# A change to a kernel

A Trainium2 kernel in Tile for eight cores. Each change is traced through the code before it is run; then its result is given, and at the end why.

## The inputs

From the reference program:

~~~python
D_MODEL = 1024
BATCH = 1
SEQ = 512
DEPTH = 2
DEC_BATCH = 1
DEC_SEQ = 512
PAST_LEN = 128
N_MIXERS = 2
EXPAND = 2
D_INNER = EXPAND * D_MODEL
N_HEADS = 8
DA_HEAD_DIM = D_INNER // (2 * N_HEADS)
DA_V_DIM = 2 * DA_HEAD_DIM
DA_QK_WIDTH = 2 * N_HEADS * DA_HEAD_DIM
DA_IN = 2 * DA_QK_WIDTH + 2 * D_INNER
ROPE_THETA = 10000.0
Q_BLOCK = 128
RET_QK_DIM = D_MODEL // N_HEADS
RET_V_DIM = D_INNER // N_HEADS
RET_QK_WIDTH = N_HEADS * RET_QK_DIM
RET_IN = 2 * RET_QK_WIDTH + 2 * D_INNER
RET_CHUNK = 128
RET_ROT_BASE = 10000.0
N_ATTN_LAYERS = (DEPTH + 1) // 2
N_RET_LAYERS = DEPTH // 2
NORM_EPS = 1e-6
SUBLN_EPS = 1e-5
kernel_name = "diffattn_retnet_bidir_encoder"
_drawn_inputs = setup_float32
def setup_float32(seed: int = 0) -> dict:
    key = jax.random.key(0)
    ks = jax.random.split(key, 16)
    f32 = jnp.float32
    base_decay = jnp.log(-jnp.log1p(-(2.0 ** (-5.0 - jnp.arange(N_HEADS, dtype=f32)))))
    return {
        "x_prompt": jax.random.normal(ks[0], (BATCH, SEQ, D_MODEL), f32),
        "x_sample": jax.random.normal(ks[1], (DEC_BATCH, DEC_SEQ, D_MODEL), f32),
        "norm_g": 1.0 + 0.02 * jax.random.normal(ks[2], (DEPTH, D_MODEL), f32),
        "da_w_in": jax.random.normal(ks[3], (N_ATTN_LAYERS, D_MODEL, DA_IN), f32) * D_MODEL ** -0.5,
        "da_lambda_q1": 0.1 * jax.random.normal(ks[4], (N_ATTN_LAYERS, DA_HEAD_DIM), f32),
        "da_lambda_k1": 0.1 * jax.random.normal(ks[5], (N_ATTN_LAYERS, DA_HEAD_DIM), f32),
        "da_lambda_q2": 0.1 * jax.random.normal(ks[6], (N_ATTN_LAYERS, DA_HEAD_DIM), f32),
        "da_lambda_k2": 0.1 * jax.random.normal(ks[7], (N_ATTN_LAYERS, DA_HEAD_DIM), f32),
        "da_subln_g": 1.0 + 0.02 * jax.random.normal(ks[8], (N_ATTN_LAYERS, DA_V_DIM), f32),
        "da_w_out": jax.random.normal(ks[9], (N_ATTN_LAYERS, D_INNER, D_MODEL), f32) * D_INNER ** -0.5,
        "ret_w_in": jax.random.normal(ks[10], (N_RET_LAYERS, D_MODEL, RET_IN), f32) * D_MODEL ** -0.5,
        "ret_decay_fwd": base_decay[None] + 0.1 * jax.random.normal(ks[11], (N_RET_LAYERS, N_HEADS), f32),
        "ret_decay_bwd": base_decay[None] + 0.1 * jax.random.normal(ks[12], (N_RET_LAYERS, N_HEADS), f32),
        "ret_subln_g": 1.0 + 0.02 * jax.random.normal(ks[13], (N_RET_LAYERS, RET_V_DIM), f32),
        "ret_w_out": jax.random.normal(ks[14], (N_RET_LAYERS, D_INNER, D_MODEL), f32) * D_INNER ** -0.5,
        "final_norm_g": 1.0 + 0.02 * jax.random.normal(ks[15], (D_MODEL,), f32),
    }
def setup_float32(seed=0):
    import zlib
    import numpy as np
    out = dict(_drawn_inputs(seed))
    spreads = {}
    factors = {'da_lambda_q1': 6.61, 'da_subln_g': 5.263, 'ret_subln_g': 5.626, 'final_norm_g': 2.862}
    for name, (base, spread) in spreads.items():
        noise = np.random.default_rng([zlib.crc32(name.encode()), seed]).standard_normal(out[name].shape)
        drawn = base * np.exp(spread * noise) if base else spread * noise
        out[name] = __import__('jax').numpy.asarray(drawn.astype(out[name].dtype))
    for name, factor in factors.items():
        out[name] = (out[name] * factor).astype(out[name].dtype)
    return out
def setup_inputs():
    return {k: jnp.asarray(v).astype(jnp.bfloat16) for k, v in setup_float32(0).items()}
~~~

## The kernel

This version passes the check below. Parts that the changes do not touch are left out, as marked.

~~~python
import math
import numpy as np
# ... lines 3 to 8 stand in the diff
ALU = mybir.AluOpType
AX = mybir.AxisListType
GROUPS = [list(range(8))]
S = 512
HD = 128
NORM_EPS = 1e-6
SUBLN_EPS = 1e-5
NA = 5
# ... lines 17 to 19 left out
def _tables():
    pos = np.arange(S, dtype=np.float32)
    inv0 = (10000.0 ** (-np.arange(0, HD, 2, dtype=np.float32) / HD)).astype(np.float32)
    inv1 = (1.0 / (10000.0 ** np.linspace(0.0, 1.0, HD // 2, dtype=np.float32))).astype(np.float32)
    out = []
    for inv in (inv0, inv1):
        ang = inv[:, None] * pos[None, :]
        c, s = np.cos(ang), np.sin(ang)
        out.append(np.concatenate([c, c], 0))
# ... lines 29 to 57 stand in the diff
        self.bufs, self.tasks, self.release, self.bias = bufs, {}, {}, 0.0
    def add(self, name, eng, dur, fn, deps=(), acq=(), rel=(), at=0.0, prio=0.0, use=()):
        assert name not in self.tasks, name
        self.tasks[name] = (fn, list(deps))
    def emit(self):
        names, done = list(self.tasks), set()
        assert sorted(ORDER) == list(range(len(names)))
        for i in ORDER:
            fn, deps = self.tasks[names[i]]
            assert done.issuperset(deps), names[i]
            fn()
            done.add(names[i])
def kernel(tc, ins, outs):
    nc = tc.nc
    from contextlib import ExitStack
    with ExitStack() as ctx:
        const = ctx.enter_context(tc.sbuf_pool(name="const", bufs=1))
        wts = ctx.enter_context(tc.sbuf_pool(name="wts", bufs=1))
        act = ctx.enter_context(tc.sbuf_pool(name="act", bufs=1))
        wk = ctx.enter_context(tc.sbuf_pool(name="wk", bufs=2))
        ps = ctx.enter_context(tc.psum_pool(name="ps", bufs=1))
        ctx.enter_context(tc.manual_schedule())
        xs = [act.tile([128, 512], BF, name=f"x{s}") for s in range(2)]
        early = wts.tile([128, 16384], BF, name="early", tag="wo2")
        xt = early[:, 0:4096].rearrange("p (i c) -> p i c", i=4)
        hTa = wts.tile([128, NA, 512], BF, name="hTa", tag="w2vg")
        hTb = wts.tile([128, 8 - NA, 512], BF, name="hTb", tag="w2qk")
# ... lines 85 to 95 left out
        pid = nc.sync.partition_id()
# ... lines 97 to 99 left out
        w1 = wts.tile([128, 8, 1024], BF, name="w1")
# ... lines 101 to 122 left out
        gf = const.tile([128, 512], BF, name="gf")
        gf4 = const.tile([128, 256], BF, name="gf4")
# ... lines 125 to 133 left out
        W = {}
# ... lines 135 to 142 left out
        def loads_a(trigger):
# ... lines 144 to 151 left out
            W["w2qk"] = wts.tile([128, 8, 256], BF, name="w2qk", tag="w2qk")
            W["w2vg"] = wts.tile([128, 8, 512], BF, name="w2vg", tag="w2vg")
# ... lines 154 to 166 left out
        def loads_b(trigger, part):
            if part == 0:
                W["wo2"] = wts.tile([128, 16, 1024], BF, name="wo2", tag="wo2")
# ... lines 170 to 174 left out
        P = Plan(dict(s=4, mm=2, t=2, pre=4, rt1=2, rt2=2, e=2, a=2, og=4, th=2, xn=2))
# ... lines 176 to 181 left out
        gT = const.tile([128, 2, 8], BF, name="gT")
        gT32 = const.tile([128, 8], F32, name="gT32")
# ... lines 184 to 189 left out
        G = {}
# ... lines 191 to 212 left out
        def f():
            z = ps.tile([128, 512], F32, name="z", tag="s", bufs=P.bufs["s"])
            for i in range(6):
                nc.tensor.matmul(z[:], zeros[:, 0:128], zeros[:], start=True, stop=True)
        P.add("warm", "PE", 2.6, f, at=0.4, acq=[("s", "z")], rel=["z"], prio=90)
        def f():
            gp = t_slot()[:, 0:16]
            nc.tensor.transpose(gp, grow[:], ident[0:16, 0:16])
            G["gp"] = gp
        P.add("gp", "PE", 0.1, f, at=2.6, acq=[("t", "gp")], prio=60)
        def f():
            nc.vector.tensor_copy(gT[:].rearrange("p l k -> p (l k)"), G["gp"])
        P.add("gT", "DVE", 0.08, f, ["gp"])
        def f():
            nc.vector.tensor_copy(gT32[:], G["gp"][:, 0:8])
# ... lines 228 to 237 left out
        def f():
            lexp = const.tile([128, 2], F32, name="lexp")
            nc.scalar.activation(lexp[:], G["lsum"][:], AF.Exp)
            G["lexp"] = lexp
        P.add("lam1", "ACT", 0.1, f, ["lam0"])
        def f():
            lexp = G["lexp"]
            nc.vector.tensor_scalar(nlam[:], lexp[:, 1:2], lexp[:, 0:1], -LAMBDA_INIT, ALU.subtract, ALU.add)
        P.add("lam", "DVE", 0.13, f, ["lam1"])
        for i in range(2):
            for two in range(2):
                def f(i=i, two=two):
                    nc.gpsimd.tensor_copy(
                        w2p[:, :, i, two, :],
                        W["w2qk"][:, :, i * 128:(i + 1) * 128].rearrange("p k (j two) -> p k two j", two=2)[:, :, two, :])
                P.add(f"w2p{i}{two}", "POOL", 0.55, f, ["ld_w2qk"])
# ... lines 254 to 256 left out
        def f():
            nc.gpsimd.iota(it, [[1, 896]], base=-384, channel_multiplier=-1, allow_small_or_imprecise_dtypes=True)
        P.add("iota", "POOL", 0.85, f, at=4.0, prio=-50)
        def f():
            dexp = const.tile([128, 2], F32, name="dexp")
            nc.scalar.activation(dexp[:], dec[:], AF.Exp)
            G["dexp"] = dexp
        P.add("dexp", "ACT", 0.1, f, at=18.0)
        def f():
            dneg = const.tile([128, 1], F32, name="dneg")
            nc.vector.tensor_scalar(dneg[:], G["dexp"][:, 0:1], -1.0, None, ALU.mult)
            nc.vector.tensor_scalar(dp, it, 0.0, dneg[:], ALU.max, ALU.mult)
        P.add("dp0", "DVE", 0.7, f, ["dexp", "iota"], at=24.0)
        def f():
            nc.vector.tensor_scalar(it, it, 0.0, G["dexp"][:, 1:2], ALU.min, ALU.mult)
        P.add("dp1", "DVE", 0.6, f, ["dp0"])
        def f():
            nc.gpsimd.tensor_tensor(dp, dp, it, ALU.add)
        P.add("dp2", "POOL", 2.0, f, ["dp1"], at=24.0)
        def f():
            kbias = const.tile([128, 1], F32, name="kbias")
            nc.vector.memset(kbias[:], -0.5 * math.log(HD))
            nc.scalar.activation(dtab[:], dp, AF.Exp, bias=kbias[:])
        P.add("dtab", "ACT", 1.0, f, ["dp2"])
        def none():
            pass
        def loading(name, dep, durs, at=0.0):
            prev = [dep] if dep else []
            for i, d in enumerate(durs):
                n = name if i == len(durs) - 1 else f"{name}.{i}"
# ... lines 287 to 292 stand in the diff
                cm = tc.collective(replica_groups=GROUPS, shared_outs=bufs, sems=len(parts), stream=stream)
                G[group] = (cm, cm.__enter__(), bufs)
            P.add(f"{group}_open", "POOL", 0.1, f, list(open_deps) + last)
            P.add(f"{group}_rdy", "NET", 0.05, none, [f"{group}_open"])
            P.add(f"{group}_rdx", "X", 0.8, none, [f"{group}_rdy"])
# ... lines 298 to 303 stand in the diff
                    if p.get("follow"):
                        p["follow"](cc.last_trigger)
                k = p["name"]
                P.add(f"{k}_send", "POOL", 0.15, f, list(p["deps"]) + [f"{group}_rdx"])
                P.add(f"{k}_wire", "NET", p["wire"], none, [f"{k}_send"])
                P.add(k, "X", 0.5, none, [f"{k}_wire"])
            def f():
                G[group][0].__exit__(None, None, None)
            P.add(f"{group}_close", "POOL", 0.01, f, [p["name"] + "_send" for p in parts])
# ... lines 313 to 317 left out
        for i in range(4):
            at = (4.2, 3.4, 5.0, 5.6)[i]
            for part, lo, hi, tag in (("a", 0, NA, "s"), ("b", NA, 8, "mm")):
                def f(i=i, part=part, lo=lo, hi=hi, tag=tag):
                    tp = ps.tile([128, hi - lo, 128], BF, name="xtp", tag=tag, bufs=P.bufs[tag])
                    for k in range(lo, hi):
# ... lines 324 to 338 stand in the diff
                if i < 3:
                    nc.scalar.activation(sq[:], xt[:, i, :], AF.Square, accum_out=acc)
                else:
                    nc.vector.scalar_tensor_tensor(sq[:], xt[:, i, :], 1.0, xt[:, i, :], ALU.mult, ALU.mult,
                                                   accum_out=acc)
            P.add(f"xss{i}", "ACT" if i < 3 else "DVE", 1.1, f, [], at=at, prio=-20)
        def f():
            nc.vector.tensor_scalar(xms[:], dss[:], 1.0 / 1024, NORM_EPS, ALU.mult, ALU.add)
        P.add("xms", "DVE", 0.07, f, [f"xss{i}" for i in range(4)])
        def f():
            rsqrt(xr[:, 0, :], xms[:])
        P.add("xpow", "POOL", 1.0, f, ["xms"])
        def f():
            nc.vector.scalar_tensor_tensor(xr[:, 2, :], xms[:], 1.0 / 16, xr[:, 0, :], ALU.mult, ALU.mult)
            nc.vector.tensor_scalar(xr[:, 3, :], xms[:], SUBLN_EPS, None, ALU.mult)
        P.add("xr23", "DVE", 0.14, f, ["xpow"])
        def f():
            nc.vector.tensor_scalar(xr[:, 1, :], xr[:, 0, :], 0.5, None, ALU.mult)
        P.add("xr1", "DVE", 0.07, f, ["xpow"])
        diag = act.tile([128, 4, 128], F32, name="diag", tag="aT0")
        def f():
            for i in range(4):
                nc.vector.tensor_scalar(diag[:, i, :], ident32[:], xr[:, 0, i:i + 1], None, ALU.mult)
        P.add("diag", "DVE", 0.8, f, ["xpow"])
        def f():
            rb = ps.tile([128, 512], F32, name="rb", tag="s", bufs=4)
            for i in range(4):
                nc.tensor.matmul(rb[:, i * 128:(i + 1) * 128], ones[:], diag[:, i, :], start=True, stop=True)
            G["rb"] = rb
        P.add("rb", "PE", 1.0, f, ["diag"], acq=[("s", "rb")])
        def f():
            nc.vector.tensor_tensor(tabr[:], tab[:, 0:2, :], G["rb"][:].unsqueeze(1).to_broadcast([128, 2, 512]), ALU.mult)
        P.add("tabr", "DVE", 1.15, f, ["rb"], rel=["rb"], at=10.5)
        def hk(l, s, k):
            if l == 0 and s == 0:
                return hTa[:, k, :] if k < NA else hTb[:, k - NA, :]
            return st[s]["hT"][:, k, :]
        def rstd_tasks(k, src, deps, at=0.0, pm=0, width=512, use=()):
            def f():
                sq = wk.tile([128, width], BF, name=f"sq{width}")
                G["ss" + k] = wk.tile([128, 1], F32, name="ss")
                nc.scalar.activation(sq[:], src(), AF.Square, accum_out=G["ss" + k][:])
            P.add("ss" + k, "ACT", 0.1 + width / 930, f, deps, at=at, use=use)
            def f():
                mp = ps.tile([128, 1], F32, name="mp", tag="t", bufs=2)[:]
                nc.tensor.matmul(mp, pair[:, pm, :], G["ss" + k][:], start=True, stop=True)
                G["mp" + k] = mp
            P.add("mp" + k, "PE", 0.05, f, ["ss" + k], acq=[("t", "mp" + k)])
            def f():
                G["ms" + k] = wk.tile([128, 1], F32, name="ms")
                nc.vector.tensor_scalar(G["ms" + k][:], G["mp" + k], 1.0 / 1024, NORM_EPS, ALU.mult, ALU.add)
            P.add("ms" + k, "DVE", 0.07, f, ["mp" + k], rel=["mp" + k])
            def f():
                G["r" + k] = wk.tile([128, 1], F32, name="rstd")
                rsqrt(G["r" + k][:], G["ms" + k][:])
            P.add("r" + k, "POOL", 0.5, f, ["ms" + k])
        def gather(l, s, src, deps, open_deps, follow=None, at=0.0):
            k = f"{l}{s}"
            rstd_tasks(k, src, deps, at)
            def f():
                xn = wk.tile([128, 512], BF, name="xn")
                nc.vector.tensor_scalar(xn[:], src(), G["r" + k][:], None, ALU.mult)
                G["xn" + k] = xn
            P.add("xn" + k, "DVE", 0.3, f, ["r" + k], acq=[("xn", "xn" + k)])
# ... lines 403 to 408 left out
            P.add("tp" + k, "PE", 0.35, f, ["xn" + k], acq=[("t", "tp" + k)], rel=["xn" + k])
            def f():
                hs = act.tile([128, 2, 4, 64], BF, name=f"hs{k}", tag=f"hs{s}")
                G["hs" + k] = hs
                for hf in range(2):
                    nc.vector.tensor_tensor(
                        hs[:, hf], G["tp" + k][:, :, hf, :],
                        gT[:, l, hf * 4:(hf + 1) * 4].unsqueeze(2).to_broadcast([128, 4, 64]), ALU.mult)
            P.add("hs" + k, "DVE", 0.7, f, ["tp" + k, "gT"], rel=["tp" + k])
            def dst():
# ... lines 419 to 422 left out
                if s == 0:
                    return [(st[s]["hT"][:].rearrange("p k (r t) -> p k r t", r=8), h)]
                return [(st[s]["hT"][:, :, g * 256:(g + 1) * 256].rearrange("p k (r t) -> p k r t", r=8),
                         h[:, :, g * 32:(g + 1) * 32]) for g in range(2)]
# ... lines 427 to 433 stand in the diff
                    if c == 0:
                        G[name] = make()
# ... lines 436 to 448 stand in the diff
                            lambda k=k: w()[:, k, c0:c0 + 256], k == 0, k == 7)
                           for i in (2 * j, 2 * j + 1) for k in range(8)], mm_tile, deps, 0.131, at, chunk=8)
        def vg(l, s, j, w, cv, cg, deps, at=0.0):
            k = f"{l}{s}{j}"
# ... lines 453 to 455 left out
            token_proj("vp" + k, l, s, j, w, cv, deps, at)
            token_proj("gp" + k, l, s, j, w, cg, deps, at)
            def f():
                if "v" + str(l) not in st[s]:
                    st[s]["v" + str(l)] = act.tile([128, 4, 256], BF, name=f"v{l}{s}", tag=f"v{s}")
                v, p = st[s]["v" + str(l)], G["vp" + k][:].rearrange("p (a b) -> p a b", a=2)
                if raw:
                    for i in range(2):
                        nc.scalar.activation(v[:, 2 * j + i, :], p[:, i, :], AF.Copy, scale=xr[:, 0, 2 * j + i:2 * j + i + 1])
                else:
                    nc.scalar.copy(v[:, two, :], p)
            P.add("v" + k, "ACT", 0.72 if raw else 0.5, f, ["vp" + k] + xd, rel=["vp" + k])
            def f():
                th = wk.tile([128, 2, 256], BF, name="th")
                G["th" + k] = th
                p = G["gp" + k][:].rearrange("p (a b) -> p a b", a=2)
                if raw:
                    for i in range(2):
                        nc.scalar.activation(th[:, i, :], p[:, i, :], AF.Tanh, scale=xr[:, 1, 2 * j + i:2 * j + i + 1])
                else:
                    nc.scalar.activation(th[:], p, AF.Tanh, scale=0.5)
            P.add("th" + k, "ACT", 0.72 if raw else 0.5, f, ["gp" + k] + xd, acq=[("th", "th" + k)], use=["gp" + k])
            def f():
                if "g" + str(l) not in st[s]:
                    st[s]["g" + str(l)] = act.tile([128, 4, 256], BF, name=f"g{l}{s}", tag=f"g{s}")
                nc.vector.scalar_tensor_tensor(
                    st[s]["g" + str(l)][:, two, :], G["th" + k][:], 1.0,
                    G["gp" + k][:].rearrange("p (a b) -> p a b", a=2), ALU.add, ALU.mult)
            P.add("g" + k, "DVE", 0.66, f, ["th" + k], rel=["gp" + k, "th" + k])
        def rope(k, dst, t0, eng, get_tab, deps, fin):
            def f():
                G["rt1" + k] = wk.tile([128, 512], BF, name="rt1")
                (nc.gpsimd if eng == "POOL" else nc.vector).tensor_tensor(
                    G["rt1" + k][:], G["pre" + k][:], get_tab()[:, t0, :], ALU.mult)
            P.add("rt1" + k, eng, 1.05 if eng == "POOL" else 0.34, f, deps, acq=[("rt1", "rt1" + k)], rel=["pre" + k])
            def f():
                t2 = wk.tile([128, 512], BF, name="rt2")
                G["rt2" + k] = t2
                for a, b in ((0, 64), (64, 0)):
                    nc.vector.tensor_tensor(t2[a:a + 64], G["pre" + k][b:b + 64], get_tab()[b:b + 64, t0 + 1, :], ALU.mult)
            P.add("rt2" + k, "DVE", 0.68, f, deps, acq=[("rt2", "rt2" + k)], rel=["pre" + k])
            def f():
                nc.vector.tensor_tensor(dst(), G["rt1" + k][:], G["rt2" + k][:], ALU.add)
# ... lines 499 to 501 left out
            def f():
                sq = wk.tile([128, 256], BF, name="osq")
                G["oss" + k] = wk.tile([128, 1], F32, name="oss", bufs=4)
                nc.scalar.activation(sq[:], G["o" + k], AF.Square, scale=root(), accum_out=G["oss" + k][:])
            P.add("oss" + k, "ACT", 0.45, f, ["o" + k] + extra, use=["o" + k])
            def f():
                G["or" + k] = wk.tile([128, 1], F32, name="orstd", bufs=4)
                oms = wk.tile([128, 1], F32, name="oms", bufs=4)
                nc.gpsimd.tensor_scalar(oms[:], G["oss" + k][:], eps(), None, ALU.add)
                rsqrt(G["or" + k][:], oms[:])
            P.add("or" + k, "POOL", 0.7, f, ["oss" + k] + extra)
            def f():
                G["og" + k] = wk.tile([128, 256], BF, name="og", bufs=4)
                nc.vector.scalar_tensor_tensor(G["og" + k][:], G["o" + k], G["or" + k][:], st[s][f"g{l}"][:, qb, :],
                                               ALU.mult, ALU.mult)
            P.add("og" + k, "DVE", 0.36, f, ["or" + k, f"g{l}{s}{qb // 2}"], acq=[("og", "og" + k)], rel=["o" + k])
            def f():
                tp = t_slot()[:, 0:256].rearrange("p (a b) -> p a b", a=2)
                for ft in range(2):
                    nc.tensor.transpose(tp[:, ft, :], G["og" + k][:, ft * 128:(ft + 1) * 128], ident[:])
                G["otp" + k] = tp
            P.add("otp" + k, "PE", 0.16, f, ["og" + k], acq=[("t", "otp" + k)], rel=["og" + k])
            def f():
                for ft in range(2):
                    nc.scalar.activation(send_slot(l, s, qb, ft), G["otp" + k][:, ft, :].rearrange(
                        "p (a b) -> p a b", a=2 if s == 0 else 4), AF.Copy, scale=sg[:, l, ft:ft + 1])
# ... lines 528 to 532 left out
            def f():
                G["o" + k] = o_tile()
                for kb in range(4):
                    nc.tensor.matmul(G["o" + k], st[s][f"aT{l}"][:, kb, qb * 128:(qb + 1) * 128], st[s][f"v{l}"][:, kb, :],
                                     start=(kb == 0), stop=(kb == 3))
            P.add("o" + k, "PE", 0.56, f, deps + [f"v{l}{s}{i}" for i in range(2)], acq=[("s", "o" + k)])
        def a2a_part(l, s, follow=None, g=None):
            x = "" if g is None else str(g)
            n = 64 if g is None else 32
            def dst():
                G[f"oR{l}{s}{x}"] = act.tile([128, 8, 2 * n], BF, name=f"oR{l}{s}{x}", tag=f"oR{s}{x}")
                return G[f"oR{l}{s}{x}"][:]
            def src():
                return [(G[f"oR{l}{s}{x}"][:], G[f"oT{l}{s}{x}"][:].rearrange("p s a b -> p s (a b)"))]
            qbs = range(4) if g is None else (2 * g, 2 * g + 1)
            return dict(name=f"a2a{l}{s}{x}", wire=0.73 if g is None else 0.36, dst=dst, src=src,
                        how=dict(rearrange="R P S F -> S P R F"), deps=[f"oT{l}{s}{qb}" for qb in qbs], follow=follow)
        def a2a(l, s, open_deps, follow=None):
            exchange(f"g_a2a{l}{s}", f"s{s}", open_deps, [a2a_part(l, s, follow)])
        def outproj(l, s, wo, at=0.0, g=None, res=None, tag="mm"):
            x = "" if g is None else str(g)
            n = 64 if g is None else 32
            k, Q = f"{l}{s}{x}", 128 // n
            C = 1024 // Q
            dur = 0.262 * 512 / 512 * (C / 512)
            def add(name, f, d, deps, first):
                P.add(name, "PE", d, f, deps, acq=[(tag, "y" + k)] if first else [], at=at)
            def f():
                G["y" + k] = ps.tile([128, C], F32, name="y", tag=tag, bufs=P.bufs[tag])
                for part in range(2):
                    for q in range(Q):
                        hf, c0 = q * C // 512, q * C % 512
                        nc.tensor.matmul(G["y" + k][q * n:(q + 1) * n, :],
                                         ident[:, hf * 64 + (g or 0) * 32:hf * 64 + (g or 0) * 32 + n],
                                         res[part]()[:, c0:c0 + C], start=(part == 0), stop=False)
            if res:
                add(f"yr{k}", f, 2 * dur, [f"xlo{s}", f"a2a{k}_send"], True)
            for p in range(4):
                def f(p=p):
                    if p == 0 and not res:
                        G["y" + k] = ps.tile([128, C], F32, name="y", tag=tag, bufs=P.bufs[tag])
                    oR = G[f"oR{k}"]
                    for kt in range(p * 4, p * 4 + 4):
                        for q in range(Q):
                            nc.tensor.matmul(G["y" + k][q * n:(q + 1) * n, :], oR[:, kt // 2, kt % 2 * n:kt % 2 * n + n],
                                             wo()[:, kt, q * C:(q + 1) * C], start=(kt == 0 and not res), stop=(kt == 15))
                add(f"y{k}" if p == 3 else f"y{k}.{p}", f, 4 * dur,
                    [f"a2a{k}", "ld_wo1" if l == 0 else "ld_wo2"] + ([f"yr{k}"] if res else []) if p == 0 else [f"y{k}.{p - 1}"], p == 0 and not res)
        def residual(s, xres):
            k = f"0{s}"
            def f():
                xn = act.tile([128, 512], F32, name=f"x{k}n")
                nc.vector.tensor_tensor(xn[:], G["y" + k][:], xres(), ALU.add)
                G["x" + k] = xn
            P.add("x" + k, "DVE", 0.66, f, ["y" + k], rel=["y" + k])
# ... lines 588 to 593 stand in the diff
                nc.gpsimd.tensor_tensor(G[f"xlo{s}"][:], G["x" + k][:], G[f"xhi{s}"][:], ALU.subtract)
            P.add(f"xlo{s}", "POOL", 1.1, f, [f"xhi{s}"])
        def layer0(s, deps):
            for h in range(2):
                for i in range(2):
                    c0 = i * 256 + h * 128
                    k = f"{s}{i}{h}"
                    n = "qk" + k
                    head_proj(n, 0, s, lambda kt, c0=c0: w1[:, kt, c0:c0 + 128], deps, at=8.9 if i else 7.0)
                    def f(i=i, n=n, k=k):
                        G["pre" + k] = wk.tile([128, 512], BF, name="pre", bufs=4)
                        nc.scalar.activation(G["pre" + k][:], G[n][:], AF.Copy, scale=HD ** -0.5 if i == 0 else 1.0)
                    P.add("e" + n, "ACT", 0.5, f, [n], rel=[n], acq=[("pre", "pre" + k)])
                    def dst(i=i, h=h):
                        if "qk"[i] not in st[s]:
                            st[s]["qk"[i]] = act.tile([128, 2, 512], BF, name=f"qk{i}{s}", tag=f"qk{i}{s}")
                        return st[s]["qk"[i]][:, h, :]
                    rope(k, dst, 0, ROPE_ENG[s], lambda: tabr if s == 0 else tab, ["e" + n] + (["tabr"] if s == 0 else []),
                         "rope" + k)
            for j in range(2):
                vg(0, s, j, lambda: w1, 512, 768, deps, at=13.5)
            for qb in range(4):
                k = f"0{s}{qb}"
                for h in range(2):
                    def f(qb=qb, h=h, k=k):
                        G[f"sc{k}{h}"] = ps.tile([128, 512], F32, name="sc", tag="s", bufs=4)
                        nc.tensor.matmul(G[f"sc{k}{h}"][:], st[s]["q"][:, h, qb * 128:(qb + 1) * 128],
                                         st[s]["k"][:, h, :], start=True, stop=True)
                    P.add(f"sc{k}{h}", "PE", 0.262, f, [f"rope{s}0{h}", f"rope{s}1{h}"], acq=[("s", f"sc{k}{h}")])
                    def f(qb=qb, h=h, k=k):
                        if h == 0:
                            G["e" + k] = wk.tile([128, 2, 512], BF, name="e")
                            G["sm" + k] = wk.tile([128, 2], F32, name="sm")
                            G["nm" + k] = wk.tile([128, 2], F32, name="nm")
                        nc.vector.tensor_reduce(G["nm" + k][:, h:h + 1], G[f"sc{k}{h}"][:], AX.X, ALU.max, negate=True)
                    P.add(f"nm{k}{h}", "DVE", 0.6, f, [f"sc{k}{h}"] + ([f"nm{k}0"] if h else []),
                          acq=[("e", "e" + k)] if h == 0 else [], use=[f"sc{k}{h}"])
                    def f(qb=qb, h=h, k=k):
                        nc.scalar.activation(G["e" + k][:, h, :], G[f"sc{k}{h}"][:], AF.Exp,
                                             bias=G["nm" + k][:, h:h + 1], accum_out=G["sm" + k][:, h:h + 1])
                    P.add(f"ex{k}{h}", "ACT", 0.66, f, [f"nm{k}{h}"], rel=[f"sc{k}{h}"])
                def f(qb=qb, k=k):
                    e, sm = G["e" + k], G["sm" + k]
                    c2 = wk.tile([128, 2], F32, name="c2")
# ... lines 638 to 651 left out
                P.add("es" + k, "DVE", 0.07, f, ["mix" + k] + (["xr23"] if s == 0 else []), rel=["e" + k])
                def f(qb=qb, k=k):
                    tp = t_slot().rearrange("p (a b) -> p a b", a=4)
                    for kb in range(4):
                        nc.tensor.transpose(tp[:, kb, :], G["a" + k][:, kb * 128:(kb + 1) * 128], ident[:])
                    G["atp" + k] = tp
                P.add("atp" + k, "PE", 0.32, f, ["mix" + k], acq=[("t", "atp" + k)], rel=["a" + k])
                def f(qb=qb, k=k):
                    if qb == 0:
                        st[s]["aT0"] = act.tile([128, 4, 512], BF, name=f"aT{s}", tag=f"aT{s}")
                    nc.scalar.copy(st[s]["aT0"][:, :, qb * 128:(qb + 1) * 128], G["atp" + k])
                P.add("aT" + k, "ACT", 0.5, f, ["atp" + k] + ([f"aT0{s}0"] if qb else []), rel=["atp" + k])
# ... lines 664 to 666 left out
        def layer1(s):
            deps = [f"ag1{s}"]
            for i in range(2):
                k = f"{s}2{i}"
                n = "rq" + k
                head_proj(n, 1, s, lambda kt, i=i: w2p[:, kt, i, :, :].rearrange("p a b -> p (a b)"), deps + W2P)
                def f(i=i, n=n, k=k):
                    G["pre" + k] = wk.tile([128, 512], BF, name="pre", bufs=4)
                    nc.scalar.activation(G["pre" + k][:], G[n][:], AF.Copy)
                P.add("e" + n, "ACT", 0.5, f, [n], rel=[n], acq=[("pre", "pre" + k)])
                def dst(i=i):
# ... lines 678 to 680 left out
                rope(k, dst, 2, "DVE", lambda: tab, ["e" + n], "rope" + k)
            for j in range(2):
                vg(1, s, j, lambda: W["w2vg"], 0, 256, deps + ["ld_w2vg"])
            for kb in range(4):
                k = f"1{s}{kb}"
                def f(kb=kb, k=k):
                    r = st[s]["r"]
                    G["rsc" + k] = ps.tile([128, 512], F32, name="rsc", tag="s", bufs=4)
                    nc.tensor.matmul(G["rsc" + k][:], r[:, 1, kb * 128:(kb + 1) * 128], r[:, 0, :], start=True, stop=True)
                P.add("rsc" + k, "PE", 0.262, f, [f"rope{s}20", f"rope{s}21"], acq=[("s", "rsc" + k)])
                def f(kb=kb, k=k):
                    if kb == 0:
                        st[s]["aT1"] = act.tile([128, 4, 512], BF, name=f"pT{s}", tag=f"aT{s}")
                    t0 = 384 - 128 * kb
                    nc.vector.tensor_tensor(st[s]["aT1"][:, kb, :], G["rsc" + k][:], dtab[:, t0:t0 + 512], ALU.mult)
                P.add("pT" + k, "DVE", 0.66, f, ["rsc" + k, "dtab"] + ([f"pT1{s}0"] if kb else []), rel=["rsc" + k])
# ... lines 697 to 719 stand in the diff
                    rows = outs[s][0, :, :] if g is None else outs[s][0, g * 256:(g + 1) * 256, :]
                    eng.dma_start(out=rows[:, q * C:(q + 1) * C].rearrange("(r t) c -> t r c", r=8),
                                  in_=G["ya" + k][q * n:(q + 1) * n, :, :])
# ... lines 723 to 730 stand in the diff
        loading("ld_w2qk", "ld_wo1", [1.46, 1.46])
        loading("ld_w2vg", "ld_w2qk", [1.56, 1.59])
        loading("ld_rest", "ld_w2vg", [0.8, 0.4, 0.3])
        loading("ld_wo2a", "a2a00_send", [1.59] * 4)
        loading("ld_wo2", "ag10_send", [1.59] * 4)
        P.bias = B0
        layer0(0, [f"x{c}{i}" for c in "ab" for i in range(4)])
        P.bias = B0 + 20.0
        gather(0, 1, lambda: xs[1][:], [], [], loads_a, at=12.5)
        P.bias = B1
        layer0(1, ["ag01"])
        P.bias = B0
        a2a(0, 0, ["v001"], lambda t: loads_b(t, 0))
        outproj(0, 0, lambda: wo1)
        residual(0, lambda: xs[0][:])
        gather(1, 0, lambda: G["x00"][:], ["x00"], ["y00"], lambda t: loads_b(t, 1))
        P.bias = B1
        a2a(0, 1, ["v011"])
        outproj(0, 1, lambda: wo1)
        residual(1, lambda: xs[1][:])
        gather(1, 1, lambda: G["x01"][:], ["x01"], ["y01"])
        P.bias = B0
        layer1(0)
        P.bias = B1
# ... lines 755 to 765 stand in the diff
~~~

## The check

Each version is built for the chip and then run in the instruction-level simulator with its race detector on. The run must end, and the outputs must be finite and agree with the reference within bounds. A version can fail by a data race, a semaphore race, a deadlock, NaN or inf, wrong values, a read of memory that it has not written, or a refusal by the build. The simulator fills memory that was never written with NaN and refuses most reads of bytes that still belong to an earlier tile. Tile gives a tile its slot at its first write; tiles of one tag take their slots in the order in which the code first writes them, while other ready work may be reordered; a deadlock over slots is found when the kernel is built.

## Change 1, to the kernel above

~~~diff
--- before.py
+++ after.py
@@ -3,6 +3,7 @@
 import ml_dtypes
 import concourse.bass as bass
 from concourse import mybir
+from concourse.libnrt import TRN2_NUM_CORES_PER_NODE, CoreAddress, get_dma_mask_from_physical, logical_to_physical_core_id
 BF = mybir.dt.bfloat16
 F32 = mybir.dt.float32
 AF = mybir.ActivationFunctionType
@@ -29,29 +30,29 @@
         out.append(np.concatenate([s, -s], 0))
     return np.stack(out, 1).astype(ml_dtypes.bfloat16)
 ORDER = [
-    178, 179, 0, 180, 1, 2, 3, 22, 26, 23, 11, 24, 18, 17, 25, 27, 19, 20, 28, 32, 29, 30, 33, 34, 35, 36, 21, 81,
-    31, 69, 70, 37, 38, 82, 71, 41, 83, 40, 39, 42, 171, 87, 43, 88, 72, 44, 85, 172, 75, 89, 173, 84, 174, 73, 76,
-    45, 86, 74, 93, 175, 77, 4, 12, 46, 176, 79, 94, 5, 177, 102, 78, 97, 47, 181, 91, 184, 103, 80, 90, 6, 182, 92,
-    107, 105, 123, 108, 126, 110, 100, 106, 109, 124, 155, 111, 95, 125, 48, 183, 127, 49, 112, 158, 50, 13, 96,
-    128, 113, 139, 98, 101, 51, 129, 115, 104, 142, 114, 99, 131, 116, 52, 287, 191, 156, 132, 130, 159, 157, 185,
-    140, 288, 160, 53, 289, 192, 14, 141, 161, 15, 117, 193, 54, 133, 118, 143, 163, 134, 162, 197, 195, 144, 194,
-    55, 164, 198, 145, 135, 16, 119, 165, 56, 196, 199, 147, 146, 10, 136, 186, 166, 120, 200, 148, 201, 57, 137,
-    121, 187, 149, 167, 202, 122, 203, 189, 188, 150, 168, 138, 58, 204, 151, 190, 59, 8, 169, 152, 239, 205, 9, 60,
-    223, 240, 153, 170, 209, 206, 154, 207, 241, 210, 224, 290, 293, 7, 291, 208, 225, 218, 61, 292, 213, 242, 226,
-    243, 294, 62, 227, 244, 295, 228, 245, 296, 63, 229, 297, 64, 246, 230, 231, 298, 308, 219, 232, 301, 309, 247,
-    310, 258, 221, 302, 274, 303, 248, 255, 222, 304, 271, 272, 216, 305, 273, 256, 299, 306, 275, 217, 257, 300,
-    307, 276, 211, 259, 311, 220, 314, 65, 277, 260, 212, 315, 261, 233, 312, 214, 279, 234, 249, 215, 280, 235,
-    263, 250, 262, 278, 281, 264, 236, 251, 282, 237, 265, 66, 238, 252, 313, 283, 266, 253, 343, 284, 254, 267,
-    316, 67, 317, 362, 268, 269, 285, 344, 270, 68, 286, 363, 318, 345, 321, 319, 347, 349, 366, 346, 320, 348, 350,
-    322, 351, 353, 323, 352, 354, 324, 325, 373, 326, 336, 375, 337, 369, 338, 355, 370, 329, 374, 330, 356, 331,
-    376, 332, 357, 359, 333, 327, 334, 371, 328, 335, 358, 372, 339, 364, 360, 342, 340, 459, 361, 377, 395, 378,
-    383, 396, 379, 389, 384, 397, 460, 365, 380, 341, 390, 461, 385, 381, 401, 367, 391, 386, 382, 368, 387, 402,
-    388, 398, 392, 399, 407, 403, 400, 405, 393, 408, 394, 404, 406, 462, 420, 465, 409, 463, 505, 410, 506, 421,
-    464, 507, 411, 412, 415, 424, 416, 431, 418, 429, 433, 427, 419, 413, 428, 414, 434, 430, 422, 417, 432, 423,
-    447, 425, 453, 448, 426, 435, 454, 449, 466, 436, 455, 467, 450, 437, 456, 451, 441, 452, 438, 457, 468, 442,
-    458, 443, 439, 469, 511, 440, 444, 512, 445, 513, 470, 446, 508, 492, 471, 509, 479, 493, 510, 472, 494, 473,
-    474, 495, 496, 475, 480, 497, 514, 481, 515, 498, 482, 499, 500, 483, 501, 484, 520, 485, 486, 487, 521, 516,
-    488, 476, 517, 523, 518, 522, 502, 477, 519, 489, 503, 478, 490, 504, 491,
+    188, 189, 0, 190, 1, 3, 2, 23, 26, 22, 11, 18, 24, 17, 25, 27, 19, 20, 33, 32, 29, 36, 38, 28, 37, 34, 30, 35,
+    39, 31, 73, 74, 75, 76, 21, 85, 86, 40, 41, 77, 87, 78, 43, 79, 44, 80, 81, 42, 45, 181, 182, 97, 46, 98, 183,
+    83, 48, 184, 82, 103, 99, 185, 84, 88, 91, 49, 101, 100, 92, 12, 4, 50, 104, 89, 93, 5, 102, 186, 90, 107, 95,
+    51, 117, 133, 118, 110, 94, 119, 134, 111, 187, 135, 105, 96, 114, 191, 6, 194, 52, 13, 192, 120, 297, 136, 121,
+    165, 112, 14, 122, 137, 106, 15, 123, 138, 53, 168, 193, 298, 54, 113, 108, 299, 139, 16, 125, 149, 109, 152,
+    55, 141, 126, 140, 124, 213, 115, 166, 150, 142, 214, 56, 167, 116, 151, 169, 127, 215, 153, 201, 57, 170, 216,
+    217, 195, 128, 171, 154, 129, 58, 143, 218, 173, 130, 144, 196, 172, 155, 174, 145, 59, 131, 175, 197, 146, 132,
+    157, 156, 198, 199, 202, 176, 60, 158, 177, 147, 200, 203, 159, 8, 148, 178, 207, 61, 204, 205, 160, 208, 161,
+    206, 62, 7, 265, 162, 209, 179, 9, 233, 266, 163, 180, 63, 226, 210, 211, 164, 64, 267, 234, 228, 300, 303, 10,
+    212, 65, 235, 236, 268, 237, 252, 229, 301, 269, 238, 66, 227, 270, 302, 239, 231, 284, 47, 230, 249, 232, 281,
+    67, 241, 240, 304, 271, 242, 305, 68, 272, 250, 306, 282, 251, 253, 283, 307, 285, 254, 219, 308, 316, 286, 317,
+    318, 255, 220, 309, 310, 273, 256, 223, 311, 221, 312, 287, 274, 275, 313, 289, 288, 276, 314, 290, 222, 277,
+    315, 291, 278, 319, 224, 322, 320, 323, 257, 292, 243, 225, 258, 293, 279, 244, 259, 280, 294, 245, 260, 295,
+    296, 246, 69, 261, 321, 247, 248, 351, 262, 324, 70, 325, 263, 357, 264, 326, 352, 329, 327, 71, 358, 328, 353,
+    354, 330, 355, 359, 72, 360, 331, 356, 361, 332, 362, 333, 379, 334, 344, 363, 345, 346, 337, 364, 377, 367,
+    383, 378, 338, 365, 339, 380, 340, 366, 384, 341, 370, 368, 335, 369, 342, 336, 381, 343, 371, 382, 347, 372,
+    350, 348, 374, 467, 397, 385, 398, 403, 386, 399, 373, 404, 468, 387, 349, 469, 391, 405, 375, 388, 409, 392,
+    376, 393, 389, 406, 410, 390, 400, 394, 401, 423, 411, 402, 413, 424, 412, 414, 407, 415, 426, 408, 427, 395,
+    416, 396, 470, 421, 473, 417, 471, 513, 418, 514, 422, 472, 515, 419, 420, 428, 425, 439, 435, 441, 436, 437,
+    429, 438, 430, 442, 432, 440, 431, 455, 433, 443, 456, 434, 449, 444, 457, 474, 450, 445, 458, 475, 451, 446,
+    452, 459, 476, 460, 453, 477, 454, 447, 461, 478, 448, 462, 516, 479, 487, 517, 463, 518, 480, 481, 464, 488,
+    482, 465, 489, 483, 466, 490, 519, 491, 522, 520, 500, 523, 492, 521, 524, 493, 501, 494, 495, 484, 502, 503,
+    496, 504, 525, 526, 485, 505, 527, 506, 497, 507, 508, 509, 528, 531, 529, 486, 498, 530, 510, 499, 511, 512,
 ]
 class Plan:
     def __init__(self, bufs):
@@ -287,6 +288,17 @@
                 P.add(n, "NET", d, none, prev, at=at, prio=100.0)
                 prev = [n]
         last = []
+        def to_rank0(cc, sem, buf, rows):
+            for arm in tc.SwitchCoreId([mybir.EngineType.Pool], n=TRN2_NUM_CORES_PER_NODE):
+                rank = arm.logical % 8
+                phys = [logical_to_physical_core_id(arm.logical - rank + r, arm.node_id_4) for r in range(8)]
+                masks = [None] + [get_dma_mask_from_physical(phys[r], phys[0]) for r in range(1, 8)]
+                if rank:
+                    to = CoreAddress.from_physical(phys[0])
+                    cc.remote_dma(rows(rank), rows(0), remote_sem=sem, pid=to.pnc, routing_id=to.rid,
+                                  dma_engine_mask=masks[rank])
+                else:
+                    cc.wait_inc(sem, sum(bin(m).count("1") for m in masks[1:]), acquire=[buf])
         def exchange(group, stream, open_deps, parts):
             def f():
                 bufs = [p["dst"]() for p in parts]
@@ -298,6 +310,9 @@
             for i, p in enumerate(parts):
                 def f(i=i, p=p):
                     cm, cc, bufs = G[group]
+                    if "rows" in p:
+                        to_rank0(cc, cc.sems[i], bufs[i], p["rows"]())
+                        return
                     inc = sum(cc.remote_dma_broadcast_einops(dst, src, remote_sem=cc.sems[i], **p["how"])
                               for dst, src in p["src"]())
                     cc.wait_inc(cc.sems[i], inc, acquire=[bufs[i]])
@@ -324,15 +339,18 @@
                         nc.tensor.transpose(tp[:, k - lo, :], xt[:, i, k * 128:(k + 1) * 128], ident[:])
                     G[f"xtp{part}{i}"] = tp
                 P.add(f"xT{part}{i}", "PE", 0.1 * (hi - lo), f, at=at, acq=[(tag, f"xtp{part}{i}")], prio=20 - i)
-            def f(i=i):
-                nc.vector.tensor_tensor(hTa[:, :, i * 128:(i + 1) * 128], G[f"xtpa{i}"][:],
-                                        gT[:, 0, 0:NA].unsqueeze(2).to_broadcast([128, NA, 128]), ALU.mult)
-            P.add(f"xa{i}", "DVE", 0.73, f, [f"xTa{i}", "gT"], rel=[f"xtpa{i}"])
-            def f(i=i):
-                for k in range(NA, 8):
-                    nc.scalar.activation(hTb[:, k - NA, i * 128:(i + 1) * 128], G[f"xtpb{i}"][:, k - NA, :], AF.Copy,
-                                         scale=gT32[:, k:k + 1])
-            P.add(f"xb{i}", "ACT", 0.75, f, [f"xTb{i}", "gT32"], rel=[f"xtpb{i}"])
+            for lo, hi in ((0, NA),) if i < 3 else ((0, 3), (3, NA)):
+                def f(i=i, lo=lo, hi=hi):
+                    nc.vector.tensor_tensor(hTa[:, lo:hi, i * 128:(i + 1) * 128], G[f"xtpa{i}"][:, lo:hi, :],
+                                            gT[:, 0, lo:hi].unsqueeze(2).to_broadcast([128, hi - lo, 128]), ALU.mult)
+                P.add(f"xa{i}" if hi == NA else "xa3.0", "DVE", 0.02 + 0.143 * (hi - lo), f, [f"xTa{i}", "gT"], rel=[f"xtpa{i}"])
+            for ks in (range(NA, 8),) if i < 3 else ([k] for k in range(NA, 8)):
+                def f(i=i, ks=ks):
+                    for k in ks:
+                        nc.scalar.activation(hTb[:, k - NA, i * 128:(i + 1) * 128], G[f"xtpb{i}"][:, k - NA, :], AF.Copy,
+                                             scale=gT32[:, k:k + 1])
+                P.add(f"xb{i}" if ks[-1] == 7 else f"xb3.{ks[0]}", "ACT", 0.25 * len(ks), f, [f"xTb{i}", "gT32"],
+                      rel=[f"xtpb{i}"])
             def f(i=i):
                 acc = dss[:, i:i + 1]
                 sq = wk.tile([128, 1024], BF, name=f"dsq{i}", tag="e")
@@ -427,7 +445,7 @@
             exchange("g_ag" + k, f"s{s}", open_deps, [dict(
                 name="ag" + k, wire=2.91, dst=dst, src=src2, how=dict(repeat="R p k t -> S p k R t"),
                 deps=["hs" + k], follow=follow)])
-        def proj_tasks(name, steps, make, deps, dur, at=0.0, chunk=4):
+        def proj_tasks(name, steps, make, deps, dur, at=0.0, chunk=4, more=None):
             n = len(steps)
             for c in range(0, n, chunk):
                 def f(c=c):
@@ -436,13 +454,20 @@
                     for out, lhs, rhs, first, final in steps[c:c + chunk]:
                         nc.tensor.matmul(out(), lhs(), rhs(), start=first, stop=final)
                 d = list(deps) if c == 0 else [f"{name}.{c - chunk}"]
+                d += more[c] if more else []
                 P.add(f"{name}.{c}" if c + chunk < n else name, "PE", dur * chunk, f, d,
                       acq=[("mm", name)] if c == 0 else [], at=at)
         def mm_tile():
             return ps.tile([128, 512], F32, name="mm", tag="mm", bufs=2)
         def head_proj(n, l, s, lhs, deps, at=0.0):
-            proj_tasks(n, [(lambda: G[n][:], lambda k=k: lhs(k), lambda k=k: hk(l, s, k), k == 0, k == 7)
-                           for k in range(8)], mm_tile, deps, 0.262, at)
+            if n == "qk000":
+                ks = [5, 0, 1, 2, 6, 3, 4, 7]
+                more = [["xb3.5"], ["xa3.0"], [], [], ["xb3.6"], ["xa3"], [], ["xb3"]]
+                deps = [d for d in deps if d not in ("xa3", "xb3")]
+            else:
+                ks, more = range(8), None
+            proj_tasks(n, [(lambda: G[n][:], lambda k=k: lhs(k), lambda k=k: hk(l, s, k), j == 0, j == 7)
+                           for j, k in enumerate(ks)], mm_tile, deps, 0.262, at, chunk=1 if more else 4, more=more)
         def token_proj(n, l, s, j, w, c0, deps, at=0.0):
             proj_tasks(n, [(lambda i=i: G[n][:, i % 2 * 256:i % 2 * 256 + 256],
                             lambda i=i, k=k: hk(l, s, k)[:, i * 128:(i + 1) * 128],
@@ -588,6 +613,8 @@
             def f():
                 G[f"xhi{s}"] = act.tile([128, 512], BF, name=f"xhi{s}")
                 nc.gpsimd.tensor_copy(G[f"xhi{s}"][:], G["x" + k][:])
+            if s == 0:
+                return
             P.add(f"xhi{s}", "POOL", 0.6, f, ["xn1" + str(s)])
             def f():
                 G[f"xlo{s}"] = act.tile([128, 512], BF, name=f"xlo{s}")
@@ -697,23 +724,33 @@
             for qb in range(4):
                 av(1, s, qb, [f"pT1{s}{kb}" for kb in range(4)])
                 gate_tasks(1, s, qb, lambda: SUBLN_EPS, lambda: 1.0 / 16, [])
+        def wts_ya():
+            return G["ya"][:]
+        def f():
+            G["ya"] = wts.tile([128, 8192], BF, name="ya", tag="w1")
+            nc.gpsimd.memset(G["ya"][:], 0.0)
+        P.add("yaz", "POOL", 5.0, f, ["gp011", "vp011", "qk111"])
         def final(s, g=None):
             x = "" if g is None else str(g)
             n = 64 if g is None else 32
             k, Q = f"1{s}{x}", 128 // n
             C = 1024 // Q
-            rstd_tasks("f" + k, lambda: G["y" + k][:], ["y" + k], pm=0 if g is None else 1, width=C, use=["y" + k])
-            def f():
-                G["yb" + k] = wk.tile([128, C], BF, name=f"yb{C}")
-                nc.vector.scalar_tensor_tensor(G["yb" + k][:], G["y" + k][:], G["rf" + k][:],
-                                               (gf if g is None else gf4)[:], ALU.mult, ALU.mult)
-            P.add("yb" + k, "DVE", 0.05 + C / 840, f, ["rf" + k], rel=["y" + k])
+            if g is None:
+                def f():
+                    G["x" + k] = act.tile([128, 512], F32, name=f"x{k}n", tag="x01n")
+                    nc.vector.tensor_tensor(G["x" + k][:], G["y" + k][:], G[f"x0{s}"][:], ALU.add)
+                P.add("x" + k, "DVE", 0.66, f, ["y" + k, "xlo1"], rel=["y" + k])
+                rstd_tasks("f" + k, lambda: G["x" + k][:], ["x" + k])
+            else:
+                rstd_tasks("f" + k, lambda: G["y" + k][:], ["y" + k], pm=1, width=C, use=["y" + k])
+            def f():
+                ya = wts_ya()[:, (s * 2 + (g or 0)) * 2048:]
+                G["ya" + k] = ya[:, 0:8 * C].rearrange("p (r c) -> p r c", r=8)
+                nc.vector.scalar_tensor_tensor(G["ya" + k][:, 0, :], G[("y" if g is not None else "x") + k][:],
+                                               G["rf" + k][:], (gf if g is None else gf4)[:], ALU.mult, ALU.mult)
+            P.add("yb" + k, "DVE", 0.05 + C / 840, f, ["rf" + k, "yaz"], rel=["y" + k] if g is not None else [])
             def dst():
-                if "ya" not in G:
-                    G["ya"] = wts.tile([128, 8192], BF, name="ya", tag="w1")
-                o = s * 4096 + (g or 0) * 2048
-                G["ya" + k] = G["ya"][:, o:o + 8 * C].rearrange("p (r c) -> p r c", r=8)
-                return G["ya" + k]
+                return wts_ya()[:, (s * 2 + (g or 0)) * 2048:(s * 2 + (g or 0)) * 2048 + 8 * C]
             def f():
                 for q in range(Q):
                     eng = nc.scalar if q % 2 and g == 1 else nc.sync
@@ -723,8 +760,8 @@
             P.add("store" + k, "X", 1.4, f, ["fin" + k])
             P.add("stored" + k, "NET", 3.2 if g is None else 1.7, none, ["store" + k])
             P.add("end" + k, "X", 2.0, none, ["stored" + k])
-            return dict(name="fin" + k, wire=2.91 if g is None else 1.46, dst=dst, src=lambda: [(G["ya" + k], G["yb" + k][:])],
-                        how=dict(repeat="R p f -> S p R f"), deps=["yb" + k])
+            return dict(name="fin" + k, wire=0.4 if g is None else 0.2, dst=dst,
+                        rows=lambda: lambda r: G["ya" + k][:, r, :], deps=["yb" + k])
         B0, B1 = 0.0, 0.0
         loading("ld_wo1a", None, [1.59] * 4, at=15.1)
         loading("ld_wo1", "ag01_send", [0.2, 0.2] + [1.59] * 4)
@@ -755,11 +792,11 @@
         layer1(1)
         P.bias = B0
         a2a(1, 0, ["v101"])
-        outproj(1, 0, lambda: W["wo2"], res=(lambda: G["xhi0"], lambda: G["xlo0"]), tag="s")
+        outproj(1, 0, lambda: W["wo2"], tag="s")
         ends = [final(0)]
         P.bias = B1
         for g in range(2):
             outproj(1, 1, lambda: W["wo2"], g=g, res=(lambda: G["xhi1"], lambda: G["xlo1"]), tag="s")
             ends.append(final(1, g))
-        exchange("g_tail", "s1", [], [a2a_part(1, 1, g=0), a2a_part(1, 1, g=1)] + ends)
+        exchange("g_tail", "s1", ["yaz"], [a2a_part(1, 1, g=0), a2a_part(1, 1, g=1)] + ends)
         P.emit()
~~~

### Trace

1. Hunks in order.
 - An import from `concourse.libnrt`.
 - `ORDER` grows from 0..523 to 0..531.
 - `to_rank0`: a per-core switch on Pool, `cc.remote_dma`, and a `wait_inc` on rank 0 only.
 - `exchange` takes a branch for parts that have `rows`.
 - `xa3` splits in two (k 0..2, 3..4) and `xb3` in three (k 5, 6, 7).
 - `proj_tasks` gets `more`. `qk000` runs in eight one-matmul tasks, k order 5,0,1,2,6,3,4,7.
 - `xhi0`/`xlo0` go.
 - `yaz` is new: a Pool memset of `ya`, wts tag "w1". `final` adds the residual on DVE for s=0 (tile tag "x01n") and writes `yb` into row 0 of `ya`.
 - The parts of `fin` use `rows`. `outproj(1, 0)` loses `res`. `g_tail` opens after `yaz`.

2. Does the `ORDER` length match? Changes: `xa3` +1, `xb3` +2, `qk000` 2→8 is +6, `xhi0`/`xlo0` −2, `yr10` −1, `yaz` +1, `x10` +1. The sum is +8, and 524+8 = 532. `assert sorted(ORDER) == list(range(len(names)))` holds.

3. Numbering the tasks. The seven tasks `xms`..`tabr` and the 25 loads pin the rest. The four i blocks begin at 17, with five tasks for i<3: i=3 is 32 `xTa3`, 33 `xTb3`, 34 `xa3.0`, 35 `xa3`, 36 `xb3.5`, 37 `xb3.6`, 38 `xb3`, 39 `xss3`. Then come 40..46 `xms`..`tabr`, 47 `yaz` (added before the first `loading`), and 48..72 the loads. `layer0(0)` starts at 73 with `qk000.0`. `ORDER` agrees: 48, 49, 50 and so on appear in rising order, and 47 stands alone much later.

4. Can a projection read `hTa`/`hTb` before the split writers? `ORDER` has 36, 38, 37, 34, 35 all before 73, and 85 (`qk010.0`) comes later still. So every reader, `qk010` included, follows all five writers in code order, although only `xa3` and `xb3` are in its list.

5. `qk000` accumulation. j=0 (k=5) has start, j=7 (k=7) has stop, and each k appears once. `more[c]` with chunk 1 gives index 5 (k=3) `xa3` and index 7 `xb3`. `qk010` (85, 86) runs between in another tile of tag "mm", so in another bank, and its start flag does not clear these bits. The Trainium skill's PSUM page limits that clearing to the output's own bank and quadrants. This is sound.

6. Slots of "mm": `xTb1`(23), `xTb0`(18), `xTb3`(33), `xTb2`(28), `qk000`(73), `qk010`(85). The readers 25 and 20 precede 33 and 28; the readers 36, 38, 37 precede 73; 30 precedes 85. Nothing is stuck here.

7. `yaz`: `G["ya"] = wts.tile([128, 8192], BF, name="ya", tag="w1")`, then the memset. Both tiles take 16384 bytes per partition, and the pool has `bufs=1`, so the memset is `ya`'s first write and takes the slot of `w1`. Are all readers of `w1` ahead of it? Its deps are only `["gp011", "vp011", "qk111"]`.

8. Numbers for `layer0(1)`. `layer0(0)` takes 73..84, 85..102 for the heads, 103..116 for `vg`, and four blocks of 16, up to 180. `gather(0,1)` is 181..194 (open 188, as `ORDER` begins 188, 189). `layer0(1)`: heads 195..218. `vg` j=0: `vp010` 219, 220; `gp010` 221, 222; v 223, th 224, g 225. j=1: `vp011` 226, 227; `gp011` 228, 229; v 230, th 231, g 232.

9. Where do they stand? `ORDER`: "227, 270, 302, 239, 231, 284, 47, 230". So 214, 227 and 229 are done and the assert passes. But 219 follows in "285, 254, 219, 308", 220 after 255, 221 in "311, 221, 312", 222 in "290, 222, 277". Each is `token_proj(..., w, ...)` with `w` = `w1`. Four tasks of 8 matmuls still read `w1` after the memset in the code order.

10. Is the numbering off by a block? The pattern checks it: 220 precedes 223 (v), 222 precedes 224 (th) and 225 (g); 227 precedes 230, 229 precedes 231. Reading the j=0 block as something else breaks these pairs. So `vp010` and `gp010` do come late.

11. Consequence: the slot of `w1` is freed only after all its accessors, the last being 222 on PE. The memset on Pool must wait for 222. Is that a plain delay, or does PE need Pool work behind the memset?

12. Following numbers: `a2a(0,0)` 297..303, `y00` 304..307, `x00` 308, `gather(1,0)`: `ss10` 309, `mp10` 310, `ms10` 311, `r10` 312 (Pool `rsqrt`), `xn10` 313 (DVE), `tp10` 314 (PE), `hs10` 315, `g_ag10` open 316 (Pool). `ORDER` has "221, 312, ... 313, ... 314, 290, 222". So on PE, 314 stands ahead of 222. 314 needs 313, which needs 312, which is on Pool behind 47.

13. The cycle: memset 47 waits for PE 222; PE 222 stands behind PE 314; 314 waits for `r10` on Pool; `r10` stands behind 47. The PSUM page gives Pool a strict FIFO queue and says that matmuls start and complete in program order. `tc.manual_schedule()` and the hand-made `ORDER` indicate that this order is kept. Free reordering of ready Pool work past the memset would escape.

14. Rest of the diff. `x10` in tag "x01n" waits for `xlo1`, with `xn11` and `xhi1` before it in the chain. All three operands of its add are written by then, and only one is in PSUM, so DVE accepts it. `g_tail` opens after `yaz`, so no remote row lands before the zeros. Rank 0 waits for the sum of the seven masks' bits; the others have no arrivals and wait for none. Rows 1..7 on the other cores are zeros, so they store zeros there. Whether their outputs are compared is not shown.

15. Weighing. The slot cycle of steps 7 to 13 comes long before the tail and does not depend on timing, provided the code order is the issue order. Wrong outputs on ranks 1..7 could matter only afterwards. The forecast is a deadlock over the slot of tag "w1", met at build; the remaining chance of a pass lies in reordering.

Verdict before the run: it deadlocks (chance of passing: 17 in 100).

### Result

The version deadlocked.

~~~text
concourse.bass_interp.DeadlockException: Deadlock detected!
Tile ya_823 (needed by I-824, InstMemset from kernel.py::731) is waiting for a slot of tag 'w1' of pool 'wts' (bufs=1); all of that tag's slots are held by w1_129.
If the tiles on a line above must be live at the same time, raise bufs= for their tag or give some of them another tag.
Core 0, ins I-909, InstRemoteDMABroadcastHostgenTriggerAnt from kernel.py::306 deadlocked waiting for instruction I-824, InstMemset from kernel.py::731 to start in instruction I-909
Core 0, ins I-910, InstRegisterAlu from kernel.py::306 deadlocked waiting for instruction I-909, InstRemoteDMABroadcastHostgenTriggerAnt from kernel.py::306 to start in instruction I-910
Core 0, ins I-952, InstTensorTensor from kernel.py::211 deadlocked waiting for instruction I-910, InstRegisterAlu from kernel.py::306 to start in instruction I-952
Core 0, ins I-967, InstTensorScalarPtr from kernel.py::418 deadlocked waiting for instruction I-952, InstTensorTensor from kernel.py::211 to complete in instruction I-967
Core 0, ins I-974, InstTensorScalarPtr from kernel.py::676 deadlocked waiting for instruction I-967, InstTensorScalarPtr from kernel.py::418 to start in instruction I-974
Core 0, ins I-979, InstMatmult from kernel.py::424 deadlocked waiting for instruction I-967, InstTensorScalarPtr from kernel.py::418 to complete in instruction I-979
Core 0, ins I-980, InstMatmult from kernel.py::424 deadlocked waiting for instruction I-967, InstTensorScalarPtr from kernel.py::418 to complete in instruction I-980
Core 0, ins I-980, InstMatmult from kernel.py::424 deadlocked waiting for instruction I-979, InstMatmult from kernel.py::424 to start in instruction I-980
Core 0, ins I-981, InstMatmult from kernels/t
~~~

## Trying a fix

Steps 7 to 13 found this fault: `ya_823` is the tile of task 47, I-824 its memset, and `w1_129` is held for tasks 219 to 222. The repair must name `vp010` and `gp010` as dependencies and place 47 behind 222.

~~~diff
--- before.py
+++ after.py
@@ -40,7 +40,7 @@
     157, 156, 198, 199, 202, 176, 60, 158, 177, 147, 200, 203, 159, 8, 148, 178, 207, 61, 204, 205, 160, 208, 161,
     206, 62, 7, 265, 162, 209, 179, 9, 233, 266, 163, 180, 63, 226, 210, 211, 164, 64, 267, 234, 228, 300, 303, 10,
-    212, 65, 235, 236, 268, 237, 252, 229, 301, 269, 238, 66, 227, 270, 302, 239, 231, 284, 47, 230, 249, 232, 281,
+    212, 65, 235, 236, 268, 237, 252, 229, 301, 269, 238, 66, 227, 270, 302, 239, 231, 284, 230, 249, 232, 281,
     67, 241, 240, 304, 271, 242, 305, 68, 272, 250, 306, 282, 251, 253, 283, 307, 285, 254, 219, 308, 316, 286, 317,
-    318, 255, 220, 309, 310, 273, 256, 223, 311, 221, 312, 287, 274, 275, 313, 289, 288, 276, 314, 290, 222, 277,
+    318, 255, 220, 309, 310, 273, 256, 223, 311, 221, 312, 287, 274, 275, 313, 289, 288, 276, 314, 290, 222, 47, 277,
     315, 291, 278, 319, 224, 322, 320, 323, 257, 292, 243, 225, 258, 293, 279, 244, 259, 280, 294, 245, 260, 295,
     296, 246, 69, 261, 321, 247, 248, 351, 262, 324, 70, 325, 263, 357, 264, 326, 352, 329, 327, 71, 358, 328, 353,
@@ -730,5 +730,5 @@
             G["ya"] = wts.tile([128, 8192], BF, name="ya", tag="w1")
             nc.gpsimd.memset(G["ya"][:], 0.0)
-        P.add("yaz", "POOL", 5.0, f, ["gp011", "vp011", "qk111"])
+        P.add("yaz", "POOL", 5.0, f, ["gp010", "vp010", "gp011", "vp011", "qk111"])
         def final(s, g=None):
             x = "" if g is None else str(g)
~~~

Every printed projection that reads `w1` now precedes the memset, while `r10` and `xn10` no longer stand behind it, so the cycle is gone. `ORDER` still holds 532 numbers, and 47 stays ahead of `g_tail_open` (513) and the first `yb` (483). No space is added. The remaining risk is the tail never reached before: the engine-mask count on rank 0, and outputs of ranks 1 to 7 if they are compared. Chance of passing: 77 in 100.

The patched version passed the check.

The run confirms that the slot cycle is gone and that the tail passes this check; the patched version was not run on a chip. The patch cures the fault and keeps the whole change, giving up only the memset's early place before 219 to 222. "The repair must name" is too strong: `emit` reads dependencies only in its assert, so moving 47 is the cure. `qk100`, `qk101`, `qk110` and the first stream's readers are still guarded by `ORDER` alone.

## Why change 1 failed

A slot is free only after all accesses of its old tile, and here each engine keeps the order of the code; both follow from the code and the message. `assert done.issuperset(deps)` checks only the readers that a list names. Before the change `ya` was allocated in the `dst` of `final`, called when `g_tail` opens, behind every printed reader of `w1`, and Pool wrote nothing to it earlier.

On a chip. The build stops while the instructions are being ordered, so no program exists and nothing reaches a chip.

The trace in hindsight. The forecast was right, and by the real cause. Steps 7 to 9 decided it, and steps 12 and 13 gave the cycle. The printed message follows it from the memset to the transposes and breaks off before 222; between memset and `rsqrt` it adds an open, likely that of `g_ag10` (316).

Step 14 is wrong in two details that do not touch the deadlock. The add of `x10` has two inputs, and its third operand is the output, which is not written beforehand. The other ranks do not wait for none: their stores come after the arms join, and a read there waits for the largest count of any arm, up to which the join pads the other arms.

The result settles the one doubt of step 13: Pool work was not reordered past the memset. The doubt over zeros on the other ranks is not a fault under this check, since the patched version has the same `to_rank0` and memset and passed. Step 14 said itself that the comparison was not shown.

To carry over. When a new tile takes over the only slot of a tag under a hand-written order, find every access of the old tile, reads and writes alike, and check whether each comes before the new tile's first write. For any that comes later, follow whether it needs work queued behind that write.
